# A change to a kernel

A Trainium2 kernel in Tile. Each change is traced through the code before it is run; then its result is given, and at the end why.

## The inputs

From the reference program:

~~~python
D_MODEL = 1024
BATCH = 1
SEQ = 512
DEPTH = 2
GRID_W = 64
CTX_LEN = 256
N_MOD = 9
D_FF = 2816
CONV_DIM = 512
CONV_WIDTH = 31
GDN_HEADS = 4
GDN_DK = 128
GDN_DV = 128
GDN_DIM = GDN_HEADS * GDN_DV
SHORT_CONV = 5
GDN_CHUNK = 64
EVEN_IN = 2 * CONV_DIM + 4 * GDN_DIM + 4 * GDN_HEADS
EVEN_MIX = CONV_DIM + GDN_DIM
S5_DIM = 512
S5_GROUP_CH = 16
S5_GROUPS = S5_DIM // S5_GROUP_CH
S5_STATE = 64
EPS = 1e-6
kernel_name = 'hybrid_conv_deltanet_s5_prefix_trunk'
_first_inputs = setup_inputs
_narrow_inputs = setup_inputs
~~~

The reference program's inputs, by name, type and shape:

~~~text
x: float32 [1, 512, 1024]
c: float32 [1, 1024]
ctx: float32 [1, 256, 1024]
c_ctx: float32 [1024]
w_mod: float32 [2, 1024, 9216]
b_mod: float32 [2, 9216]
norm_g: float32 [2, 3, 1024]
ffn_w13: float32 [2, 2, 1024, 5632]
ffn_w2: float32 [2, 2, 2816, 1024]
final_g: float32 [1024]
e_w_in: float32 [1, 1024, 3088]
e_conv_w: float32 [1, 31, 512]
e_conv_b: float32 [1, 512]
e_cln_g: float32 [1, 512]
e_cln_b: float32 [1, 512]
e_sconv_w: float32 [1, 5, 1536]
e_a_log: float32 [1, 2, 4]
e_dt_bias: float32 [1, 2, 4]
e_onorm_g: float32 [1, 128]
e_w_out: float32 [1, 1024, 1024]
o_w_in: float32 [1, 1024, 512]
o_lam_re: float32 [1, 2, 32, 64]
o_lam_im: float32 [1, 2, 32, 64]
o_log_step: float32 [1, 2, 32]
o_b_re: float32 [1, 2, 32, 64, 16]
o_b_im: float32 [1, 2, 32, 64, 16]
o_c_re: float32 [1, 2, 32, 16, 64]
o_c_im: float32 [1, 2, 32, 16, 64]
o_d: float32 [1, 512]
o_w_out: float32 [1, 512, 2048]
~~~

## The kernel

This version passes the check below. Parts that the changes do not touch are left out, as marked.

~~~python
from contextlib import ExitStack
import concourse.bass as bass
import concourse.tile as tile
from concourse import mybir
from concourse.masks import make_identity
from concourse._compat import with_exitstack
F32 = mybir.dt.float32
F32R = mybir.dt.float32r
I32 = mybir.dt.int32
BF16 = mybir.dt.bfloat16
AF = mybir.ActivationFunctionType
ALU = mybir.AluOpType
P = 128
D = 1024
KD = 8
NX = 512
NCTX = 256
NT = NX + NCTX
FF = 2816
NFC = 22
EPS = 1e-6
STOP = 99
NRAW = 3
# ... lines 24 to 29 stand in the diff
@with_exitstack
def trunk_kernel(
    ctx: ExitStack,
    tc: tile.TileContext,
    x, c, ctxt, c_ctx, w_mod, b_mod, norm_g, ffn_w13, ffn_w2, final_g,
# ... lines 35 to 38 left out
):
    nc = tc.nc
    ctx.enter_context(tc.manual_schedule())
    V, SC, GP = nc.vector, nc.scalar, nc.gpsimd
    pools = {}
    def open_pool(key, side="left", bufs=1, name=None):
        pools[key] = tc.tile_pool(name=name or key, bufs=bufs, side=side)
        return pools[key].__enter__()
    def close_pool(key):
        pools.pop(key).__exit__(None, None, None)
    const = ctx.enter_context(tc.tile_pool(name="const", bufs=1))
    wraw = ctx.enter_context(tc.tile_pool(name="wraw", bufs=NRAW))
    wspl = ctx.enter_context(tc.tile_pool(name="wspl", bufs=NHI))
    psum = ctx.enter_context(tc.tile_pool(name="psum", bufs=7, space=bass.MemoryType.PSUM))
    psum_mod = ctx.enter_context(tc.tile_pool(name="psm", bufs=1, space=bass.MemoryType.PSUM))
    def PS(name):
        return psum.tile([P, 512], F32, tag="ps", name=name)
    ident = const.tile([P, P], F32, name="ident")
    make_identity(nc, ident)
    ones = const.tile([P, P], F32, name="ones")
    nc.vector.memset(ones, 1.0)
    hT = const.tile([P, KD, NT], F32, name="hT")
    XS, CS = slice(0, NX), slice(NX, NT)
    mm = nc.tensor.matmul
    class Load:
        def __init__(self, emit):
            self.emit, self.raw = emit, None
    class Job:
        def __init__(self, load, view, shape, split=True):
            self.load, self.view, self.shape, self.split, self.late, self.slow = load, view, shape, split, False, False
            self.out = None
    def step(fn, *jobs):
        return (fn, list(jobs))
    def run_steps(steps):
        jobs = [j for _, js in steps for j in js]
        for j, before in T["early"]:
# ... lines 75 to 78 left out
        def pump_loads():
            while st["nl"] < len(loads) and st["nl"] < st["freed"] + NRAW:
                ld = loads[st["nl"]]
                ld.raw = wraw.tile([P, 2048], F32, tag="raw", name=f"raw{st['nl']}")
# ... lines 83 to 87 left out
        def advance(js):
            while st["nj"] < len(jobs):
# ... lines 90 to 98 left out
                hi = wspl.tile([P] + list(j.shape), F32R, tag="whi", name=f"wh{st['nj']}")
                lo = wspl.tile([P] + list(j.shape), F32R, tag="wlo", name=f"wl{st['nj']}")
# ... lines 101 to 104 left out
        def rel(n=9):
# ... lines 106 to 110 left out
        for fn, js in steps:
# ... lines 112 to 133 left out
    def interleave(a, b, start, every):
        r, pos = list(a), float(start)
        for z in b:
            r.insert(min(int(pos), len(r)), z)
            pos += every + 1
        return r
    def with_bg(steps, gen, n):
        def wrap(fn):
            def f(*w):
                fn(*w)
                for _ in range(n):
                    next(gen, None)
            return f
        return [(wrap(fn) if any(j.split for j in js) else fn, js) for fn, js in steps]
    NP1 = 121
    par = const.tile([P, NP1], F32, name="par")
    cwT = const.tile([P, 124], F32, name="cwT")
    cs = const.tile([P, KD, 32], F32, name="cs")
    bmc = const.tile([P, 2, 72], F32, name="bmc")
    modc = [const.tile([P, 2, 72], F32, name=f"modc{l}") for l in range(2)]
    gsc = [const.tile([P, 3, 2, KD], F32, name=f"gsc{l}") for l in range(2)]
# ... lines 155 to 161 stand in the diff
    mrow_p = ctx.enter_context(tc.tile_pool(name="mrow", bufs=1))
    np_ = ctx.enter_context(tc.tile_pool(name="norm", bufs=1))
    tmp = ctx.enter_context(tc.tile_pool(name="tmp", bufs=2))
    acc = np_.tile([P, NT + 8], F32, name="acc")
    rst = np_.tile([P, NT + 8], F32, name="rst")
    SAW = 888
    STR = {"x": (XS, 0), "c": (CS, 1)}
    T = {"hold": True, "pend": [], "early": []}
    def pend(*fs):
        T["pend"] += fs
    def pop_pend(at=None):
        while T["pend"] and (at is None or T["pend"][0][0] <= at):
            T["pend"].pop(0)[1]()
    def pop_one():
        if T["pend"]:
            T["pend"].pop(0)[1]()
    def sq_acc(m, s, tag="sq", eng=None):
        n = s.stop - s.start
        if m == 0:
            SC.activation(acc[:, s], hT[:, 0, s], AF.Square)
            return
        sq = tmp.tile([P, SAW if tag == "sa" else NX], F32, tag=tag, name=f"sq{m}")
        SC.activation(sq[:, :n], hT[:, m, s], AF.Square)
        (eng or V).tensor_tensor(acc[:, s], acc[:, s], sq[:, :n], ALU.add)
    def rsqrt_newton(dst, src_ps, scale, n):
        m = tmp.tile([P, NX], F32, tag="rs_m", name="rs_m")[:, :n]
        u = tmp.tile([P, NX], F32, tag="rs_u", name="rs_u")[:, :n]
        SC.activation(dst, src_ps, AF.Abs_reciprocal_sqrt, bias=eps_c, scale=scale)
        V.tensor_scalar(m, src_ps, scale, EPS, ALU.mult, ALU.add)
        V.tensor_tensor(u, dst, dst, ALU.mult)
        V.scalar_tensor_tensor(u, u, -0.5, m, ALU.mult, ALU.mult)
        V.scalar_tensor_tensor(dst, u, 1.5, dst, ALU.add, ALU.mult)
    def stat(z):
        s, i = STR[z]
        n = (s.stop - s.start) // P
# ... lines 197 to 202 stand in the diff
        V.tensor_tensor(u, r, r, ALU.mult)
        V.scalar_tensor_tensor(u, u, -0.5, m, ALU.mult, ALU.mult)
        V.scalar_tensor_tensor(r, u, 1.5, r, ALU.add, ALU.mult)
    def spread(z, keep=True):
        s, i = STR[z]
        n = s.stop - s.start
        pb = PS("rrow")[:, :n]
        for j in range(n // P):
            mm(pb[:, hs(j)], st4[:, i, 0, j:j + 1].to_broadcast([P, P]), ident, start=True, stop=True)
# ... lines 212 to 223 stand in the diff
                SC.copy(rst[:, s], src)
            sh = modc[l][:, v, 3 * i * 8 + k:3 * i * 8 + k + 1]
            if k in lane:
                SC.activation(t, t, AF.Identity, bias=sh)
                SC.activation(hi, t, AF.Copy)
                GP.tensor_tensor(lo, t, hi.bitcast(F32), ALU.subtract)
                if last:
                    last()
                last = None
                yield k
                continue
            SC.activation(hi, t, AF.Identity, bias=sh)
            if last:
                last()
            last = (lambda lo, t, sh, hi: lambda: V.scalar_tensor_tensor(lo, t, sh, hi.bitcast(F32), ALU.add, ALU.subtract))(lo, t, sh, hi)
            yield k
        if last:
            last()
    def normalise(l, i, z, pb=None, lane=(), extra=(), adv=(2,)):
        hi, lo = T["xn" + z]
        extra = list(extra)
# ... lines 245 to 251 left out
    def open_xn(z, side="left"):
        p = open_pool("xn" + z, side=side)
        n = NX if z == "x" else NCTX
        T["xn" + z] = (p.tile([P, KD, n], F32R, name="xnh" + z), p.tile([P, KD, n], F32R, name="xnl" + z))
# ... lines 256 to 258 left out
    def split(hi, lo, src):
        SC.activation(hi, src, AF.Copy)
        V.tensor_tensor(lo, src, hi.bitcast(F32), ALU.subtract)
    def mmk(targets, w, first, last):
        wh, wl = w
        for ps, xh, xl in targets:
            mm(ps, wh, xh, start=first, stop=False)
        for ps, xh, xl in targets:
            mm(ps, wh, xl, start=False, stop=False)
        for ps, xh, xl in targets:
            mm(ps, wl, xh, start=False, stop=last)
    def xk(z, k):
        hi, lo = T["xn" + z]
# ... lines 272 to 312 left out
    def mod_one(l, n):
        res = {}
        def mk(kk):
# ... lines 316 to 318 left out
            def fn(raw):
                if kk == 0:
                    res["ps"] = psum_mod.tile([P, 512], F32, tag="pmod", name=f"mod{l}{n}")
                for a in range(2):
                    for j in range(2):
                        o = 64 * a + 32 * j
                        mm(res["ps"][o:o + 32], cs[:, 2 * kk + a, :], raw[:, a * D + j * 512:a * D + j * 512 + 512],
                           start=(kk == 0), stop=(kk == 3))
                if kk == 3:
                    res["rt"] = rt = mrow_p.tile([P, 512], F32, tag="rt", name=f"rt{l}{n}")
                    SC.copy(rt, res["ps"])
# ... lines 330 to 340 left out
    def mod_steps(l, g):
        nb = 4
        res = {}
        def mk(k):
            def emit(raw):
                nc.sync.dma_start(raw[:, :nb * 512], w_mod[l, k * P:(k + 1) * P, g * 2048:g * 2048 + nb * 512])
            def fn(raw):
                if k == 0:
                    res["ps"] = psum_mod.tile([P, 512], F32, tag="pmod", name=f"mod{l}{g}")
                for j in range(nb):
                    mm(res["ps"][32 * j:32 * j + 32], cs[:, k, :], raw[:, j * 512:(j + 1) * 512],
                       start=(k == 0), stop=(k == KD - 1))
                if k == KD - 1:
                    res["rt"] = rt = mrow_p.tile([P, 512], F32, tag="rt", name=f"rt{l}{g}")
                    SC.copy(rt[:32 * nb], res["ps"][:32 * nb])
# ... lines 356 to 368 left out
    def ffn_steps(l, fi, zf, zt, nxt, parts=PARTS, rest=None):
# ... lines 370 to 374 left out
        def evac(z, gslot, a, b):
            s, _ = STR[z]
# ... lines 377 to 389 left out
        def up(gslot):
            def fn(w):
                ws = [(lambda a: lambda k: (w[0][:, a, k], w[1][:, a, k]))(a) for a in range(2)]
                bk = project(ws, zs, names=["ua", "ub"])
                for z in zs:
                    evac(z, gslot, bk[z][0], bk[z][1])
            return fn
        def resid(m, z, ps, lastpart, eng=None):
            s, v = STR[z]
            V.scalar_tensor_tensor(hT[:, m, s], ps, ml[:, v, gate * 8 + m:gate * 8 + m + 1], hT[:, m, s], ALU.mult, ALU.add)
            if lastpart:
                sq_acc(m, s, "rs_u" if eng else "sq", eng)
        def gk(z, k):
            s, _ = STR[z]
# ... lines 404 to 411 left out
        def down(c0, nk, lastpart):
# ... lines 413 to 415 left out
            def both(q):
                def fn(w):
                    for i in range(0, per, 2):
                        bk = banks([f"d{i}", f"d{i + 1}"], zs)
                        for z in zs:
                            for ii in range(2):
                                for k in range(nk):
                                    mmk([(bk[z][ii], *gk(z, k))], W(w, i + ii, k), k == 0, k == nk - 1)
                                if z == "x":
                                    resid(q * per + i + ii, z, bk[z][ii], False)
                            for ii in range(2 if z == "c" else 0):
                                resid(q * per + i + ii, z, bk[z][ii], False)
                return fn
            def tail(*ws):
                SC.activation(st4[:, 0, 0, 0:1], eps_c, AF.Abs_reciprocal_sqrt)
                z0 = zt[0]
                for m in range(0, KD, 2):
                    bk = banks([f"t{m}", f"t{m + 1}"], z0)[z0]
                    for ii in range(2):
                        for k in range(nk):
                            mmk([(bk[ii], *gk(z0, k))], W(ws[m // per], m % per + ii, k), k == 0, k == nk - 1)
                    for ii in range(2):
                        resid(m + ii, z0, bk[ii], True)
                if len(zt) == 1:
                    T["rel"]()
                    return
                z1, held = zt[1], []
                for m in range(0, KD, 2):
                    bk = banks([f"t{m}", f"t{m + 1}"], z1)[z1]
                    for ii in range(2):
                        for k in range(nk):
                            mmk([(bk[ii], *gk(z1, k))], W(ws[m // per], m % per + ii, k), k == 0, k == nk - 1)
                        if m + ii == 1:
                            stat(z0)
                        if m + ii == 2:
# ... lines 451 to 456 stand in the diff
            if lastpart:
                st.append(step(tail, *jobs))
            else:
                for q in range(nj):
                    st.append(step(both(q), jobs[q]))
        up_jobs = [pair_job(w13, j * P, FF + j * P, P, KD) for j in range(NFC)]
        up_jobs[1].slow = l + fi > 0
        j0 = 0
        for p, nk in enumerate(parts):
            if p == 0:
                st.append(step(up_first, up_jobs[0], up_jobs[1]))
            for j in range(j0 if p else 2, j0 + nk):
                st.append(step(up(j - j0), up_jobs[j]))
# ... lines 470 to 472 left out
    dram = ctx.enter_context(tc.tile_pool(name="dram", bufs=1, space=bass.MemoryType.DRAM))
# ... lines 474 to 487 left out
    hs = lambda h: slice(h * P, (h + 1) * P)
# ... lines 489 to 556 left out
    def even_steps():
        W_in = e_w_in[0]
        def glu_evac(m, z, a, b):
            hb = T["hb"][m % 2]
            s, _ = STR[z]
# ... lines 562 to 583 left out
        def glu(m):
            def fn(w):
                bk = project([(lambda a: lambda k: (w[0][:, a, k], w[1][:, a, k]))(a) for a in range(2)], ("x", "c"))
                held_back()
                sa = tmp.tile([P, SAW], F32, tag="sa", name="gl")[:, :NT]
                for z in "xc":
                    s, _ = STR[z]
                    SC.activation(sa[:, s], bk[z][1], AF.Sigmoid)
                    V.tensor_tensor(sa[:, s], bk[z][0], sa[:, s], ALU.mult)
                nc.sync.dma_start(bass.AP(tensor=hD.tensor, offset=hD[m - 2, 0:1, 15:16].offset, ap=[[HW, P], [79, 8], [1, 64]]),
                                  sa[:, XS].rearrange("p (r w) -> p r w", w=64))
                nc.sync.dma_start(hD[m - 2, :, 647:903], sa[:, CS])
                conv_taps(TAPU)
            return step(fn, pair_job(W_in, m * P, 512 + m * P, P, KD))
        def qkv(q):
            def fn(w):
# ... lines 600 to 631 left out
        def held_back():
            for t in T["sqq"]:
                i, h = t // 4, t % 4
                sq = tmp.tile([P, SAW], F32, tag="sa", name=f"sq{t}")
# ... lines 636 to 651 left out
                ts = tmp.tile([P, 512], F32, tag="rs_m", name="ts")
# ... lines 653 to 658 left out
        def gate(q):
            def fn(w):
                bk = project([(lambda i: lambda k: (w[0][:, k, hs(i)], w[1][:, k, hs(i)]))(i) for i in range(2)], ("x", "c"))
                held_back()
                for i in range(2):
                    sa = tmp.tile([P, SAW], F32, tag="sa", name="sg")
                    SC.activation(sa[:, XS], bk["x"][i], AF.Silu)
                    SC.activation(sa[:, CS], bk["c"][i], AF.Silu)
                    nc.sync.dma_start(sgD[2 * q + i], sa[:, :NT])
                conv_taps(11, tick=tick)
# ... lines 669 to 671 left out
            ab = [tmp.tile([P, 512], F32, tag="rs_u", name="abT") for _ in range(2)]
# ... lines 673 to 768 left out
        def ktok(h):
            def fn():
                to_tokens(T["qk"][:, 4 + h], kD, h)
# ... lines 772 to 779 left out
        for _ in range(2):
# ... lines 781 to 783 left out
    def gdn_ticks():
# ... lines 785 to 798 left out
        WM = [wkp.tile([P, 256], F32, name=f"wm{i}") for i in range(4)]
# ... lines 800 to 817 left out
        def wk(t, d, hp):
            w = WK[t % 2][:, (d * 2 + hp) * 512:(d * 2 + hp) * 512 + 512]
            VV = Vs[d][t % 2][:, hp * 512:hp * 512 + 512]
            bl = lambda l: lev[:, d, l].unsqueeze(1).to_broadcast([P, 2, P])
            return w[:, :256], w[:, 256:], VV, VV[:, :256], VV[:, 256:], bl
        def prep(t, d, hp):
            cp = ORDER[d][t]
            cols = slice(cp * P, (cp + 1) * P)
            col = lambda a, h: a[:, cp * 8 + d * 4 + 2 * hp + h:cp * 8 + d * 4 + 2 * hp + h + 1]
            DT, N, VV, Vv, Vt, bl = wk(t, d, hp)
            Ns = DT
            Pt = Ps[d][t % 2][:, hp * 256:hp * 256 + 256]
            bg = PS("growbc")
            for h in range(2):
                mm(bg[:, hs(h)], col(cst[:, G], h).to_broadcast([P, P]), ident, start=True, stop=True)
            b0 = PS("gq")
            for h in range(2):
                mm(b0[:, h * 256:h * 256 + 256].rearrange("p (a f) -> p a f", a=2),
                   qk[:, 4 + 2 * hp + h, cols], qk[:, 2 * hp + h:2 * hp + h + 5:4, cols], start=True, stop=True)
            for h in range(2):
                V.scalar_tensor_tensor(DT[:, hs(h)], bg[:, hs(h)], col(cst[:, G], h), neg[:, d], ALU.subtract, ALU.min)
            SC.activation(DT, DT, AF.Exp)
            yield
# ... lines 841 to 847 stand in the diff
                o = h * 256
                V.scalar_tensor_tensor(Pt[:, hs(h)], b0[:, o:o + P], col(cst[:, RK], h), DT[:, hs(h)], ALU.mult, ALU.mult)
            GP.tensor_tensor(H2(Ns), H2(N), bl(1), ALU.mult)
            yield
            yield
            yield
            bt = PS("vt")
            for h in range(2):
                nc.tensor.transpose(bt[:, hs(h)], Vv[:, hs(h)], ident)
            SC.copy(Vt, bt[:, :256])
            yield
        def levels(t, d, hp):
            Ns, N, VV, Vv, Vt, bl = wk(t, d, hp)
            Wm = WM[d * 2 + hp]
            for l in range(6):
                w = PS("w")
                for h in range(2):
                    mm(w[:, hs(h)], Ns[:, hs(h)], Vt[:, hs(h)], start=True, stop=True)
                SC.copy(Wm, w[:, :256])
                if l < 5:
# ... lines 868 to 880 stand in the diff
            cols = slice(cp * P, (cp + 1) * P)
            col = lambda a, h: a[:, cp * 8 + d * 4 + h:cp * 8 + d * 4 + h + 1]
            Vv, Pt = Vs[d][t % 2], Ps[d][t % 2]
            S = Sst[d]
            vn = tmp.tile([P, 512], F32, tag="rs_u", name="vn")
            if t > 0:
                Xt = tmp.tile([P, 512], F32, tag="rs_m", name="Xt")
                ks = PS("ks")
                for h in range(4):
                    mm(ks[:, hs(h)], qk[:, 4 + h, cols], S[:, hs(h)], start=True, stop=True)
                for h in range(4):
                    V.scalar_tensor_tensor(Xt[:, hs(h)], ks[:, hs(h)], col(cst[:, NEG], h), vs[d][:, hs(h)], ALU.mult, ALU.add)
                yield
                qs = PS("qs")
                for h in range(4):
                    mm(qs[:, hs(h)], qk[:, h, cols], S[:, hs(h)], start=True, stop=True)
                tq = tmp.tile([P, 512], F32, tag="sq", name="tq")
# ... lines 898 to 906 left out
                vk = tmp.tile([P, 512], F32, tag="rs_m", name="vk")
# ... lines 908 to 940 left out
                    sqo = tmp.tile([P, 512], F32, tag="sq", name="sqo")
# ... lines 942 to 947 left out
        def run(gens, late, after):
            n = 0
            while gens or late:
                if n == after or not gens:
                    gens, late = gens + late, []
# ... lines 953 to 965 left out
        for t in range(-1, 5):
            gens = ([scan(t, d) for d in range(2)] if t >= 0 else []) + [levels(t + 1, *a) for a in four]
# ... lines 968 to 970 left out
        for _ in bg:
            yield
    def merge_ctx():
        close_pool("work")
        open_xn("c")
        hi, lo = T["xnc"]
# ... lines 977 to 989 left out
    def head_out(z, h, chunks, sg):
        hi, lo = T["xn" + z]
# ... lines 992 to 1003 left out
    def merge_x():
        close_pool("mxB")
        open_xn("x")
        hi, lo = T["xnx"]
# ... lines 1008 to 1010 left out
            sg = tmp.tile([P, 512], F32, tag="rs_u", name="sgx")
# ... lines 1012 to 1018 left out
    def side_work(cvs, cp):
        def load(m):
            t = tmp.tile([P, SAW], F32, tag="sa", name="lnc")
            b = bass.AP(tensor=cD.tensor, offset=cD[m].offset, ap=[[CW, P], [79, 8], [1, 64]])
            nc.sync.dma_start(t[:, XS].rearrange("p (r w) -> p r w", w=64), b)
            nc.sync.dma_start(t[:, CS], cD[m, :, 632:888])
            return t
# ... lines 1026 to 1043 left out
        for z in ("x", "c"):
            s, _ = STR[z]
            ps = PS("lnm")[:, :s.stop - s.start]
# ... lines 1047 to 1061 left out
        for z in ("x", "c"):
            s, _ = STR[z]
            n = s.stop - s.start
            ps = PS("lnv")
# ... lines 1066 to 1076 left out
    def out_proj(l, w_dram, z, after):
        s, v = STR[z]
        def mk(q):
            def fn(w):
                bk = project([(lambda i: lambda k: (w[0][:, k, hs(i)], w[1][:, k, hs(i)]))(i) for i in range(2)], (z,))[z]
                pop_one()
                for i in range(2):
                    m = 2 * q + i
                    V.scalar_tensor_tensor(hT[:, m, s], bk[i], modc[l][:, v, 40 + m:41 + m], hT[:, m, s], ALU.mult, ALU.add)
                    sq_acc(m, s, "sa")
                if q == 3:
                    after()
# ... lines 1089 to 1092 left out
    QsD = dram.tile([4, P, 2048], F32, name="QsD")
    CAD = dram.tile([4, P, 2304], F32, name="CAD")
    RTD = dram.tile([4, P, 2, 768], F32, name="RTD")
# ... lines 1096 to 1102 left out
    def s5_build():
        tt = GP.tensor_tensor
        p = open_pool("s5b", side="right")
        slot = lambda nm: p.tile([P, 2304], F32, tag="A", name=nm)
# ... lines 1107 to 1111 left out
        A0 = slot("prm")
# ... lines 1113 to 1164 left out
        for _ in range(7):
# ... lines 1166 to 1240 left out
        for b in range(4):
            col8 = lambda a: a[:, b * 8:b * 8 + 8].rearrange("p (d c) -> p d c", d=2).unsqueeze(3).to_broadcast([P, 2, 4, 16])
            raw = p.tile([P, 2, 128], F32, tag="braw", name="braw")
# ... lines 1244 to 1271 left out
                    qe = tmp.tile([P, NX], F32, tag="rs_m", name="qe")
# ... lines 1273 to 1315 left out
            GP.memset(rt[0][:, :, 0:1], 1.0)
            GP.memset(rt[1][:, :, 0:1], 0.0)
            for lv in range(7):
# ... lines 1319 to 1327 left out
                tt(dst[0], dst[0], t0, ALU.subtract)
                tt(t0, src[1], Wc, ALU.mult)
                tt(dst[1], src[0], Ws, ALU.mult)
                tt(dst[1], dst[1], t0, ALU.add)
                if lv > 2:
                    yield
# ... lines 1334 to 1348 stand in the diff
                nc.sync.dma_start(raw.rearrange("p (k f) -> p k f", k=4), o_w_in[0, half * 512:half * 512 + 512].rearrange("(k p) f -> p k f", p=P))
            return Load(emit)
        v4 = lambda raw: raw.rearrange("p (k f) -> p k f", k=4)
        def fn(*ws):
            pop_pend()
            p = open_pool("s5A", side="right")
# ... lines 1355 to 1362 stand in the diff
                mm(ps, ah, wh, start=(k == 0), stop=False)
                mm(ps, ah, wl, start=False, stop=False)
                mm(ps, al, wh, start=False, stop=(k == KD - 1))
            pss = [PS(f"u{s}")[:96] for s in range(6)]
            for k in range(KD):
                for s in range(6):
                    one(pss[s], s, k)
            for s in range(6):
                SC.copy(Ut[:, :, s], pss[s].rearrange("p (g c) -> p g c", c=16))
            for s in (6, 7):
                ps = PS(f"u{s}")[:96]
                for k in range(KD):
# ... lines 1375 to 1385 stand in the diff
        km = p.tile([P, 8, 128], F32, tag="km", name="km")
# ... lines 1387 to 1393 stand in the diff
        p1 = T["s5C"]
# ... lines 1395 to 1403 stand in the diff
                    pu = PS("pu")
                    for g4 in range(4):
# ... lines 1406 to 1417 stand in the diff
                cs_ = slice(d * 4, d * 4 + 4)
                pb = [PS("qr"), PS("qi")]
                for i in range(2):
                    for q in range(4):
# ... lines 1422 to 1428 stand in the diff
                V.tensor_tensor(Z[0][:, cs_], Z[0][:, cs_], t_[:, cs_], ALU.add)
                V.tensor_tensor(Z[1][:, cs_], pi, cosT[:, cs_], ALU.mult)
                V.tensor_tensor(t_[:, cs_], pr, sinT[:, cs_], ALU.mult)
                V.tensor_tensor(Z[1][:, cs_], Z[1][:, cs_], t_[:, cs_], ALU.subtract)
# ... lines 1433 to 1439 stand in the diff
            a0 = tmp.tile([P, 512], F32, tag="sq", name="a0").rearrange("p (c n) -> p c n", c=8)
            V.tensor_tensor(a0, Z[0][:, :, zs], cosT[:, :, zs], ALU.mult)
            V.tensor_tensor(t2, Z[1][:, :, zs], sinT[:, :, zs], ALU.mult)
            def rev(a):
                e = a[:, 4:8, 63:64]
                return bass.AP(tensor=e.tensor, offset=e.offset, ap=[list(e.ap[0]), list(e.ap[1]), [-1, 64]])
            V.tensor_tensor(X[0][:, 0:4], a0[:, 0:4], t2[:, 0:4], ALU.subtract)
            V.tensor_tensor(rev(X[0]), a0[:, 4:8], t2[:, 4:8], ALU.subtract)
            V.tensor_tensor(a0, Z[0][:, :, zs], sinT[:, :, zs], ALU.mult)
            V.tensor_tensor(t2, Z[1][:, :, zs], cosT[:, :, zs], ALU.mult)
# ... lines 1450 to 1456 stand in the diff
                    mm(pys[g2][:64, q * 128:q * 128 + 128], U[0][:, 2 * q + g2, 32:96], km[:, 2 * q + g2], start=True, stop=False)
                for d, t0 in ((0, 1), (1, 0)):
                    cl = d * 4 + q
                    for i in range(2):
                        for g2 in range(2):
                            rows = slice(g2 * 64, g2 * 64 + 64)
                            mm(pys[g2][:64, q * 128:q * 128 + 128], X[i][rows, cl],
                               CA[rows, i, cl, t0 * 16:t0 * 16 + 128], start=False, stop=(d == 1 and i == 1))
            zt_ = p2.tile([64, 8, 128], F32, tag="zt", name="zt", bufs=1)
            for g2 in range(2):
                SC.activation(zt_.rearrange("p s (q g h) -> p g q s h", q=4, g=2)[:, g2],
                              pys[g2][:64].rearrange("p (q s h) -> p q s h", q=4, s=8), AF.Gelu_apprx_tanh)
            yield
            pz = PS("pz")
            for s in range(8):
                nc.tensor.transpose(pz[:, s * 64:s * 64 + 64], zt_[:, s], ident[:64, :64])
# ... lines 1473 to 1493 stand in the diff
            def fn(w):
                zh, zl = T["z"]
                for i in range(2):
                    m = 2 * j + i
                    pa, pg = PS(f"sa{m}"), PS(f"sg{m}")
                    for a, ps in ((1, pg), (0, pa)):
                        for k in range(4):
                            mmk([(ps, zh[:, k], zl[:, k])], (w[0][:, a, k, hs(i)], w[1][:, a, k, hs(i)]), k == 0, k == 3)
                    t = tmp.tile([P, SAW], F32, tag="sa", name=f"sgl{m}")
                    SC.activation(t[:, XS], pg, AF.Sigmoid)
                    V.tensor_tensor(t[:, XS], pa, t[:, XS], ALU.mult)
                    hv = hT[:, m, XS].rearrange("p (n s) -> p s n", s=8)
                    V.scalar_tensor_tensor(hv, t[:, XS].rearrange("p (s n) -> p s n", s=8), modc[1][:, 0, 40 + m:41 + m], hv, ALU.mult, ALU.add)
                    sq_acc(m, XS)
                if j == 3:
                    after()
            return step(fn, pair_job(W, j * 256, D + j * 256, 256, 4))
# ... lines 1511 to 1514 left out
        SC.dma_start(fg, bass.AP(tensor=final_g.tensor, offset=final_g.offset, ap=[[0, P], [1, D]]))
# ... lines 1516 to 1557 left out
    def head_par():
# ... lines 1559 to 1564 left out
        pb = PS("pb")
# ... lines 1566 to 1585 left out
    def nxt_norm(l, i):
        def f(z, pb, extra, release):
            if extra:
                extra[3] = (lambda e: lambda: (e(), release()))(extra[3])
            normalise(l, i, z, pb, LANE if extra else (), extra, (1, 4) if extra else ())
        return f
# ... lines 1592 to 1597 left out
    def program():
        S = []
# ... lines 1600 to 1628 left out
        ticks = [step(start, mj)] + [step(lambda: next(g, None)) for _ in range(NTICK)] + [step(lambda: [None for _ in g] and None)]
        ms = m_steps(0, (3,)) + mod_one(0, 8) + m_steps(1, range(3))
        m3, m8 = m_steps(1, (3,)), mod_one(1, 8)
        S += interleave(ticks[:8], ms[:2], 1, 0.4) + interleave(ticks[8:], ms[2:], 0, 1.7)
        oc = out_proj(0, e_w_out[0], "c", proj_after("c", nxt_norm(0, 2)))
        ox = out_proj(0, e_w_out[0], "x", proj_after("x", nxt_norm(0, 2)))
        lt = [step(lambda: next(T["run"], None)) for _ in range(NLAST)]
        S += [call(merge_ctx), call(lambda: T.update(run=T["last"]()))]
        S += lt[:3] + oc[:1] + lt[3:] + [call(merge_load)] + oc[1:2] + [call(merge_x)] + oc[2:3] + [call(merge_heads)] + oc[3:] + ox
        if STOP == 2:
            return S + [call(pop_pend)] + [call(close_pool, "xnx"), call(close_pool, "xnc")]
        S += [call(open_g)]
        build = s5_build()
        f1 = ffn_steps(0, 1, ("c", "x"), zs, nxt_norm(1, 0), rest=zs)
        up = uproj_step()
        up[1][1].slow = True
        f2 = ffn_steps(1, 0, zs, zs, nxt_norm(1, 1) if STOP == 4 else nxt_u)
# ... lines 1646 to 1662 stand in the diff
            return S + [call(pop_pend), call(close_pool, "gt"), call(close_pool, "xnx")]
        f3 = ffn_steps(1, 1, ("x",), ("x",), None)
        T["early"] += [(f3[0][1][0], m8[0][1][0]), (f3[0][1][1], m8[1][1][0])]
        S += m8[:1] + [call(pop_one)] + m8[1:3] + [call(pop_one)] + m8[3:4] + f3[:1] + m8[4:] + f3[1:]
        S += [call(pop_pend), call(close_pool, "gt"), call(close_pool, "xnx")]
# ... lines 1668 to 1696 left out
def kernel(**inputs):
# ... lines 1698 to 1704 left out
    for name in _INS:
        a = _np.ascontiguousarray(inputs[name])
        arrays[f"in_{name}_dram"] = a
        args.append(nc.dram_tensor(f"in_{name}_dram", a.shape, _mybir.dt.from_np(a.dtype), kind="ExternalInput").ap())
    for i, (shape, dtype) in enumerate(_OUTS):
        dt = _mybir.dt.from_np(_np.dtype(dtype))
        args.append(nc.dram_tensor(f"out_{i}_dram", shape, dt, kind="ExternalOutput").ap())
    for name, a in _constants().items():
        arrays[f"in_{name}_dram"] = a
        args.insert(-1, nc.dram_tensor(f"in_{name}_dram", a.shape, _mybir.dt.float32, kind="ExternalInput").ap())
# ... lines 1715 to 1718 left out
~~~

## The check

Each version is built for the chip and then run in the instruction-level simulator with its race detector on. The run must end, and the outputs must be finite and agree with the reference within bounds. A version can fail by a data race, a semaphore race, a deadlock, NaN or inf, wrong values, a read of memory that it has not written, or a refusal by the build. The simulator fills memory that was never written with NaN and refuses most reads of bytes that still belong to an earlier tile. Tile gives a tile its slot at its first write; tiles of one tag take their slots in the order in which the code first writes them, while other ready work may be reordered; a deadlock over slots is found when the kernel is built.

## Change 1, to the kernel above

~~~diff
--- before.py
+++ after.py
@@ -24,6 +24,7 @@
 NHI = 2
 PARTS = [2, 4, 4, 4, 4, 4]
 NTICK = 83
+S5ORDER = "A0 B0 A1 m m B1 C0 m A2 D0 B2 C1 m A3 D1 B3 m C2 m D2 m C3 D3"
 LANE = (2, 4)
 TAPU = 6
 NLAST = 6
@@ -155,7 +156,7 @@
     pick = const.tile([P, 4], F32, name="pick")
     id4 = ident.rearrange("p (a j c) -> p a j c", a=2, j=2)[:, :, :, 0:2]
     V.tensor_tensor(pick.rearrange("p (j v) -> p j v", j=2), id4[:, 0], id4[:, 1], ALU.add)
-    st4 = const.tile([P, 2, 3, 4], F32, name="st4")
+    st4 = const.tile([P, 2, 4, 4], F32, name="st4")
     eps_c = const.tile([P, 1], F32, name="eps_c")
     V.memset(eps_c, EPS)
     NORM_O, CONVB_O, CLNG_O, CLNB_O, ONORM_O, SCONV_O = 0, 48, 52, 56, 60, 61
@@ -197,6 +198,10 @@
         ps = PS("rms")
         for j in range(n):
             mm(ps[:, j:j + 1], acc[:, s.start + j * P:s.start + j * P + P], ones[:, 0:1], start=True, stop=True)
+        stat_fin(z, ps[:, :n])
+    def stat_fin(z, ps):
+        s, i = STR[z]
+        n = (s.stop - s.start) // P
         r, m, u = (st4[:, i, q, :n] for q in range(3))
         SC.activation(r, ps[:, :n], AF.Abs_reciprocal_sqrt, bias=eps_c, scale=1.0 / D)
         V.tensor_scalar(m, ps[:, :n], 1.0 / D, EPS, ALU.mult, ALU.add)
@@ -212,12 +217,12 @@
         if keep:
             SC.copy(rst[:, s], pb)
         return pb
-    def modulated(l, i, work, pb=None, lane=()):
+    def modulated(l, i, work, pb=None, lane=(), tag="sq"):
         last = None
         pb = dict(pb or {})
         for z, k, hi, lo in work:
             s, v = STR[z]
-            t = tmp.tile([P, NX], F32, tag="rs_m" if k in lane else "sq", name=f"nt{k}")[:, :s.stop - s.start]
+            t = tmp.tile([P, NX], F32, tag="rs_m" if k in lane else tag, name=f"nt{k}")[:, :s.stop - s.start]
             src = pb.pop(z, None)
             V.scalar_tensor_tensor(t, hT[:, k, s], gsc[l][:, i, v, k:k + 1], rst[:, s] if src is None else src, ALU.mult, ALU.mult)
             if src is not None:
@@ -451,6 +456,9 @@
                             pb = spread(z0, keep=False)
                     held += bk
                 T["rel"](1)
+                if getattr(nxt, "own", False):
+                    nxt(z0, pb, held, resid, lambda: T["rel"]())
+                    return
                 nxt(z0, pb, [(lambda m: lambda: resid(m, z1, held[m], True, GP))(m) for m in range(KD)], lambda: T["rel"]())
                 pend(((1, 2), lambda: stat(z1)), ((1, 4), lambda: nxt(z1, spread(z1, keep=False), (), lambda: None)))
             jobs = [down_job(c0, nk, q) for q in range(nj)]
@@ -841,7 +849,7 @@
             for h in range(2):
                 o = h * 256
                 V.scalar_tensor_tensor(N[:, hs(h)], b0[:, o + P:o + 2 * P], col(sc[:, BRK2], h), DT[:, hs(h)], ALU.mult, ALU.mult)
-            E = V if t == 0 and hp == 0 else GP
+            E = V
             E.tensor_tensor(H2(Vv), H2(N), bl(0), ALU.mult)
             E.tensor_tensor(H2(Vv), ident.unsqueeze(1).to_broadcast([P, 2, P]), H2(Vv), ALU.subtract)
             for h in range(2):
@@ -868,13 +876,17 @@
                     GP.tensor_tensor(H2(Ns), H2(N), bl(l + 2), ALU.mult)
                 yield
                 b = PS("b")
-                n = 512 if l < 5 else 256
+                s_ = 2 << l
+                na = 2 if l < 5 else 1
+                half = lambda a, z: a.rearrange("p (b t e) -> p b t e", t=2, e=s_)[:, :, z]
                 for h in range(2):
-                    mm(b[:, hs(h)], Wm[:, hs(h)], Vv[:, hs(h)], start=True, stop=True)
+                    mm(b[:, h * 64:h * 64 + 64], Wm[:, hs(h)], half(Vv[:, hs(h)], 1 - d), start=True, stop=True)
                 if l < 5:
                     for h in range(2):
-                        mm(b[:, hs(2 + h)], Vv[:, hs(h)], Wm[:, hs(h)], start=True, stop=True)
-                V.tensor_tensor(VV[:, :n], VV[:, :n], b[:, :n], ALU.subtract)
+                        mm(b[:, 128 + h * 64:192 + h * 64], Vv[:, hs(h)], half(Wm[:, hs(h)], d), start=True, stop=True)
+                e = half(VV, 1 - d)
+                va = bass.AP(tensor=e.tensor, offset=e.offset, ap=[list(e.ap[0]), [256 + (2 * d - 1) * s_, na], [2 * s_, 128 // s_], [1, s_]])
+                V.tensor_tensor(va, va, b[:, :128 * na].rearrange("p (a b e) -> p a b e", a=na, e=s_), ALU.subtract)
                 yield
         def scan(t, d):
             cp = ORDER[d][t]
@@ -1334,15 +1346,36 @@
             GP.dma_start(RTD[b].rearrange("p i n -> p (i n)"), A_[:, :1536])
             yield
         close_pool("s5b")
-    def nxt_u(z, pb, extra, release):
-        if extra:
-            for key in ("gt", "xnx", "xnc"):
-                close_pool(key)
-            p = open_pool("xnu")
-            hi, lo = T["u"] = (p.tile([P, KD, NT], F32R, name="uh"), p.tile([P, KD, NT], F32R, name="ul"))
-            for q in "xc":
-                T["xn" + q] = (hi[:, :, STR[q][0]], lo[:, :, STR[q][0]])
-        nxt_norm(1, 1)(z, pb, extra, release)
+    def nxt_u(z, pb, held, resid, release):
+        for key in ("gt", "xnx", "xnc"):
+            close_pool(key)
+        p = open_pool("xnu")
+        hi, lo = T["u"] = (p.tile([P, KD, NT], F32R, name="uh"), p.tile([P, KD, NT], F32R, name="ul"))
+        gx, gc = (modulated(1, 1, [(q, k, hi[:, k, STR[q][0]], lo[:, k, STR[q][0]]) for k in range(KD)], {q: b}, (), tag)
+                  for q, b, tag in (("x", pb, "sq"), ("c", None, "rs_m")))
+        next(gx)
+        T["adv"]()
+        next(gx)
+        ps = PS("rms8")
+        for m in range(KD):
+            resid(m, "c", held[m], False)
+            sq = tmp.tile([P, NX], F32, tag="rs_u", name=f"sq{m}")
+            SC.activation(sq[:, :NCTX], hT[:, m, CS], AF.Square)
+            for j in range(2):
+                mm(ps[:, j * 8 + m:j * 8 + m + 1], sq[:, hs(j)], ones[:, 0:1], start=True, stop=True)
+        release()
+        V.tensor_reduce(st4[:, 1, 3, 0:2], ps[:, :16].rearrange("p (j m) -> p j m", j=2), mybir.AxisListType.X, ALU.add)
+        stat_fin("c", st4[:, 1, 3, 0:2])
+        next(gx)
+        T["adv"]()
+        spread("c")
+        next(gc)
+        next(gc)
+        for g in [q for _ in range(6) for q in (gx, gc)]:
+            next(g, None)
+        for g in (gx, gc):
+            next(g, None)
+    nxt_u.own = True
     def uproj_step():
         def u_load(half):
             def emit(raw):
@@ -1355,8 +1388,8 @@
             T["Ut"] = Ut = p.tile([96, 32, 8, 16], F32, name="Ut")
             T["perm"] = p.tile([96, 2, 96], F32, name="perm")
             SC.dma_start(T["perm"], k_perm.rearrange("d a b -> a d b"))
-            T["s5C"] = open_pool("s5C", side="right")
-            T["s5in"] = s5_load1(0, SC), *s5_load2(0, SC)
+            T["s5C"] = open_pool("s5C", side="right", bufs=2)
+            T["s5in"] = s5_loads(0, SC)
             def one(ps, s, k):
                 wh, wl = ws[k // 4][0][:, k % 4], ws[k // 4][1][:, k % 4]
                 ah, al = T["u"][0][:, k, s:NT:8], T["u"][1][:, k, s:NT:8]
@@ -1375,11 +1408,7 @@
                     one(ps, s, k)
                 SC.copy(Ut[:, :, s], ps.rearrange("p (g c) -> p g c", c=16))
         return step(fn, Job(u_load(0), v4, (4, 512)), Job(u_load(1), v4, (4, 512)))
-    def s5_load1(b, q):
-        Qs = T["s5C"].tile([P, 2, 8, P], F32, tag="Qs", name="Qs")
-        q.dma_start(Qs.rearrange("p i c f -> p (i c f)"), QsD[b])
-        return Qs
-    def s5_load2(b, q):
+    def s5_loads(b, q):
         p = T["s5C"]
         CA = p.tile([P, 2, 8, 144], F32, tag="CA", name="CA")
         q.dma_start(CA.rearrange("p i c f -> p (i c f)"), CAD[b])
@@ -1387,7 +1416,7 @@
         for rr in range(8):
             q.dma_start(km[rr * 16:rr * 16 + 16], MD[b, :, :, (7 - rr) * 16:(7 - rr) * 16 + 128].rearrange("g c f -> c g f"))
         return CA, km
-    def s5_ticks():
+    def s5_blocks():
         close_pool("xnu")
         p = open_pool("s5z")
         T["z"] = zh, zl = (p.tile([P, 4, NX], F32R, name="zh"), p.tile([P, 4, NX], F32R, name="zl"))
@@ -1395,9 +1424,10 @@
         p2 = open_pool("s5D", side="right", bufs=2)
         Ut, perm = T["Ut"], T["perm"]
         def block(b):
-            Qs = s5_load1(b, nc.sync) if b else T["s5in"][0]
+            q = nc.sync if b else SC
             RT = p2.tile([P, 2, 8, 96], F32, tag="RT", name="RTt")
-            (nc.sync if b else SC).dma_start(RT.rearrange("p i c n -> p i (c n)"), RTD[b])
+            q.dma_start(RT.rearrange("p i c n -> p i (c n)"), RTD[b])
+            CA, km = s5_loads(b, q) if b else T["s5in"]
             U = [p2.tile([P, 8, 96], F32, tag=f"U{d}", name=f"U{d}") for d in range(2)]
             for d in range(2):
                 for kk in range(2):
@@ -1406,12 +1436,12 @@
                         g = b * 8 + kk * 4 + g4
                         mm(pu[:, g4 * 96:g4 * 96 + 96], Ut[:, g].rearrange("p s c -> p (s c)"), perm[:, d], start=True, stop=True)
                     SC.copy(U[d][:, kk * 4:kk * 4 + 4], pu[:, :384].rearrange("p (g n) -> p g n", n=96))
-                yield
+            yield
+            Qs = T["Qs"].rearrange("p (i c f) -> p i c f", i=2, c=8)
             rho = tmp.tile([P, SAW], F32, tag="sa", name="rho")[:, :768].rearrange("p (c n) -> p c n", c=8)
             GP.tensor_copy(rho, s5c[:, b * 8:b * 8 + 8].unsqueeze(2).to_broadcast([P, 8, 96]))
             GP.memset(rho[:, :, 0:1], 0.0)
-            CA, km = s5_load2(b, nc.sync) if b else T["s5in"][1:]
-            Z = [p1.tile([P, 8, 96], F32, tag=f"Z{i}", name=f"Z{i}") for i in range(2)]
+            Z = [p2.tile([P, 8, 96], F32, tag=f"Z{i}", name=f"Z{i}", bufs=1) for i in range(2)]
             t_ = tmp.tile([P, SAW], F32, tag="sa", name="t_")[:, :768].rearrange("p (c n) -> p c n", c=8)
             cosT, sinT = RT[:, 0], RT[:, 1]
             for d in range(2):
@@ -1422,7 +1452,6 @@
                         for g2 in range(2):
                             mm(pb[i][g2 * 64:g2 * 64 + 64, q * 96:q * 96 + 96], Qs[:, i, d * 4 + q, g2 * 64:g2 * 64 + 64],
                                U[d][:, 2 * q + g2], start=True, stop=True)
-                yield
                 pr, pi = (a[:, :384].rearrange("p (c n) -> p c n", n=96) for a in pb)
                 V.tensor_tensor(Z[0][:, cs_], pr, cosT[:, cs_], ALU.mult)
                 V.tensor_tensor(t_[:, cs_], pi, sinT[:, cs_], ALU.mult)
@@ -1433,7 +1462,6 @@
             fl = lambda a: a.rearrange("p c n -> p (c n)")
             for i in range(2):
                 V.tensor_tensor_scan(fl(Z[i]), fl(rho), fl(Z[i]), 0.0, ALU.mult, ALU.add)
-            yield
             zs = slice(31, 95)
             X = [tmp.tile([P, 512], F32, tag=("rs_m", "rs_u")[i], name=f"Xs{i}").rearrange("p (c n) -> p c n", c=8) for i in range(2)]
             t2 = t_[:, :, 0:64]
@@ -1450,7 +1478,6 @@
             V.tensor_tensor(X[1][:, 0:4], a0[:, 0:4], t2[:, 0:4], ALU.add)
             V.tensor_tensor(rev(X[1]), a0[:, 4:8], t2[:, 4:8], ALU.add)
             yield
-            yield
             pys = [PS("py0"), PS("py1")]
             for q in range(4):
                 for g2 in range(2):
@@ -1473,21 +1500,26 @@
             SC.activation(zh[:, b], pz, AF.Copy)
             V.tensor_tensor(zl[:, b], pz, zh[:, b].bitcast(F32), ALU.subtract)
             yield
+        return [block(b) for b in range(4)]
+    def s5_steps(more):
         gens = []
-        nb = 0
-        n = 0
-        while gens or nb < 4:
-            if nb < 4 and n % 4 == 0:
-                gens.append(block(nb))
-                nb += 1
-            for g in list(gens):
-                if next(g, "end") == "end":
-                    gens.remove(g)
-            n += 1
-            yield
-        close_pool("s5D")
-        close_pool("s5C")
-        close_pool("s5A")
+        def stage(b, ch):
+            def load(raw):
+                nc.sync.dma_start(raw, QsD[b])
+            def fn(*raw):
+                if not gens:
+                    gens.extend(s5_blocks())
+                if raw:
+                    T["Qs"] = raw[0]
+                next(gens[b], None)
+            return step(fn, *([Job(Load(load), lambda raw: raw, None, split=False)] if ch == "B" else []))
+        def end():
+            for key in ("s5D", "s5C", "s5A"):
+                close_pool(key)
+        r, more = [], list(more)
+        for z in S5ORDER.split():
+            r += [more.pop(0) for _ in range(min(len(more), 1))] if z == "m" else [stage(int(z[1]), z[0])]
+        return r + more + [step(end)]
     def glu_steps(after):
         W = o_w_out[0]
         def mk(j):
@@ -1646,17 +1678,13 @@
         S += with_bg(f1, build, 2)
         if STOP == 3:
             return S + [call(pop_pend)] + [call(close_pool, "gt"), call(close_pool, "xnx"), call(close_pool, "xnc")]
-        S += with_bg(f2, build, 2)
-        S += [step(lambda: [None for _ in build] and None)]
+        S += with_bg(f2[:-2], build, 2) + [step(lambda: [None for _ in build] and None)] + f2[-2:]
         if STOP == 4:
             S += [call(close_pool, "gt")]
         if STOP == 4:
             return S + [call(pop_pend)] + [call(close_pool, "xnx"), call(close_pool, "xnc")]
-        T["early"] += [(j, m3[0][1][0]) for j in up[1]]
-        S += m3[:1] + [up]
-        h = s5_ticks()
-        ticks = [step(lambda: next(h, None)) for _ in range(30)] + [step(lambda: [None for _ in h] and None)]
-        S += interleave(ticks, m3[1:], 1, 0.5)
+        S += [up]
+        S += s5_steps(m3)
         S += glu_steps(proj_after("x", nxt_norm(1, 2)))
         S += [call(close_pool, "s5z"), call(open_xn, "x"), call(open_g)]
         if STOP == 5:
~~~

### Trace

1. The hunks, in order.
   - `S5ORDER` is new.
   - `st4` grows from 3 to 4 rows.
   - `stat` is split into `stat` and `stat_fin`, and `modulated` takes a `tag`.
   - `tail` hands `held` and `resid` to an `own` successor.
   - `prep` always uses V.
   - `levels` computes half of the columns and subtracts through a hand-built `va`.
   - `nxt_u` is rewritten, with a PSUM tile `rms8`.
   - `s5C` gets `bufs=2` and loses `Qs` and `Z`. `Z` goes to `s5D` with `bufs=1`, and `Qs` arrives as a raw weight slot.
   - `block` has four segments, ordered by `s5_steps`.
   - The build generator is drained before `f2[-2:]`, and the `m3` placement changes.

2. `st4[:, 1, 3, 0:2]` needs row 3, which now exists. `stat_fin` receives `ps[:, :n]` and slices it again to the same n. It uses rows 0..2, so its input in row 3 is not overwritten.

3. `prep`: `E = V` writes `Vv` from `N`, `lev` and `ident`, all in SBUF. Of the operands in this stretch only `b0` is in PSUM, and it appears only in the V operations around it. Legal, and the data dependencies are unchanged.

4. `levels`: does the half update hit the right columns? `DT[p,f]` is built from G[f]-G[p], so for d=0 the kept entries have p<f, if `neg` masks that side (its lines are left out). `b` is Wm.T @ Vv with Wm = Ns.T @ Vt, hence V Ns V. Its nonzero columns are those of Ns, the second half of each 2s block: index 1-d = 1. The transposed product has its nonzero columns in the first half, index d. For d=1 both swap.

5. Addresses, l=0: s_=2, `e` starts at 2 for d=0. `va` has dims [256-2, 2], [4, 64], [1, 2]. With a=0 it covers 2,3,6,7.. up to 255; with a=1 it starts at 256, half 0 of Vt. For d=1, e starts at 0 and a=1 starts at 258, half 1. Middle, l=3: s_=16, 8 blocks of stride 32. Last, l=5: s_=64, na=1, two blocks of stride 128, columns 64..127 and 192..255 for d=0. On the PSUM side, V's product takes columns 0..127 (64 per head) and Vt's 128..255, which matches `(a b e)`. All dims stay within one partition, inside the 512-wide slice `VV`. Three free dims also appear in the passing `tt` operands shaped [P, 2, 4, 16].

6. The matmul's moving operand is [P, b, e] while its output is a flat [P, 64]. Both hold 64 elements per partition. Passing code reshaped the output for `gq`; whether the builder insists on that is not printed and the Trainium skill does not say. It remains a residual doubt. The four `start=True` groups share one bank, but each is a single matmul, and the skill's PSUM page says a first matmul clears bits, not data. Nothing accumulates afterwards.

7. `nxt_u`: does each generator finish? `gx` advances 3 times, then 6 in the loop: eight yields plus the end, where the last `lo` is written. `gc` advances 2+6 = 8, and the closing `next(g, None)` runs its last write. All k in 0..7 are covered. Tag "sq" (2 slots): t for k+1 needs t of k-1, whose last read was issued during k. Tag "rs_m" behaves the same for `gc`, and `rs_u` holds only the transient squares.

8. Is rst for c written before `gc`? `spread("c")` copies it first, after `stat_fin("c")` sets row 0. `rst[:, XS]` is copied inside the first `gx` step. `resid` updates hT c before each square, and `gc` starts after all eight. The sums: column j*8+m of `rms8` is one matmul each, 16 written, and the reduce reads exactly 16 over m.

9. PSUM slots: 7. Live allocations are held pairs (if `banks`, left out, packs two 256-wide outputs per bank), `rms`, `pb` and `rms8`. In order: h0, rms, h1, pb, h2, h3, rms8 = 7; the eighth, spread c, takes rms's slot, and rms was last read in `stat_fin`. No cycle. The argument order of the new `tensor_reduce` is not verifiable from the printed lines.

10. Could the `QsD[b]` raw load be issued before the build generator writes it? `pump_loads` runs at most 3 beyond `freed`. At the drain step, the loads ahead are the last up job, the tail jobs, and the two `up` loads before B0's. With at least two tail jobs (`ws[m // per]`), B0 is sixth. The drain precedes B0's load, so the write is traced first. The shapes are [P, 2048] on both sides, and 2*8*128 = 2048 in the view.

11. Block segments: A (RT, CA, km, U), B (through X), C (pys, zt), D (pz). Four `next` calls each.
   - `U[0]`, CA and km have 2 slots and are last read in C; `U[1]` is last read in B. A2 follows C0, and A3 follows C1.
   - RT is last read in B. A2 follows B0, and A3 follows B1.
   - X has 2 slots, live from B to C. B2 follows C0, and B3 follows C1.
   - `zt` has 1 slot. C1 follows D0, C2 follows D1, and C3 follows D2.
   - `Z`, `rho`, `t_` and `a0` die inside B.

   `m` steps run while both X pairs are live (B3 m C2). Their printed tiles are `rt` in `mrow` and `pmod`; lines 356 to 368 are left out.

12. Space, since s5 is tight. Visible const tiles: 512+512+24576+484+496+1024+576+1152+384+16+128+4 = 29864. Then wraw 24576, wspl at (4,512) 32768, norm 6208, mrow 2048, tmp 7104+12288 = 19392. Sum 114856. New s5: s5A 17152, s5C 26624, s5D 12288+12288+4096+6144 = 34816, s5z 16384 = 94976. Total 209832, against about 208 KiB. The slack is about 3,000 bytes for the unprinted consts. The old peak of the s5 phase, at `uproj`, was 17152+27648+49152 = 93952, so that phase grows by 1024 bytes. It fits on the printed lines.

13. Pool order: `s5b` closes by the drain at the latest, before `s5A` opens on the right. `xnu` closes in A0 before `s5z`. The end step closes s5D, s5C, s5A in stack order, after D3. `pop_pend` in `uproj` no longer needs the c statistics, since `nxt_u` produced them all.

14. Weighing: no certain fault was found. The riskiest new access is the subtraction through `va`, closed by `[256 + (2 * d - 1) * s_, na]` agreeing with halves 1-d and d. Next is the prefetched `QsD` read, closed by the drain placed before `f2[-2:]`. Residual risk is a build refusal, from the 1 KiB growth or the operand shapes. The forecast is that the version passes.

Verdict before the run: it passes the check (chance of passing: 77 in 100).

### Result

The version passed the check.

## Why change 1 passed

A near version deadlocked:

~~~text
DeadlockException: Deadlock detected!
Tile nt1_19627 (needed by I-19628, InstTensorScalarPtr from kernel.py::226) is waiting for a slot of tag 'sq' of pool 'tmp' (bufs=2); all of that tag's slots are held by nt0_19624, nt2_19610.
Tile raw186_19937 (needed by I-19938, InstDMACopy from kernel.py::350) is waiting for a slot of tag 'raw' of pool 'wraw' (bufs=3); all of that tag's slots are held by raw183_19289, raw184_19557, raw185_19618.
If the tiles on a line above must be live at the same time, raise bufs= for their tag or give some of them another tag.
  line 1742, in kernel: with _tile.TileContext(nc) as tc:
~~~

From that version to this one (the hunks that bear on the fault; 14 others are left out):

~~~diff
--- before.py
+++ after.py
@@ -217,10 +218,10 @@
             SC.copy(rst[:, s], pb)
         return pb
-    def modulated(l, i, work, pb=None, lane=()):
+    def modulated(l, i, work, pb=None, lane=(), tag="sq"):
         last = None
         pb = dict(pb or {})
         for z, k, hi, lo in work:
             s, v = STR[z]
-            t = tmp.tile([P, NX], F32, tag="rs_m" if k in lane else "sq", name=f"nt{k}")[:, :s.stop - s.start]
+            t = tmp.tile([P, NX], F32, tag="rs_m" if k in lane else tag, name=f"nt{k}")[:, :s.stop - s.start]
             src = pb.pop(z, None)
             V.scalar_tensor_tensor(t, hT[:, k, s], gsc[l][:, i, v, k:k + 1], rst[:, s] if src is None else src, ALU.mult, ALU.mult)
@@ -1347,6 +1352,6 @@
         p = open_pool("xnu")
         hi, lo = T["u"] = (p.tile([P, KD, NT], F32R, name="uh"), p.tile([P, KD, NT], F32R, name="ul"))
-        gx, gc = (modulated(1, 1, [(q, k, hi[:, k, STR[q][0]], lo[:, k, STR[q][0]]) for k in range(KD)], {q: b})
-                  for q, b in (("x", pb), ("c", None)))
+        gx, gc = (modulated(1, 1, [(q, k, hi[:, k, STR[q][0]], lo[:, k, STR[q][0]]) for k in range(KD)], {q: b}, (), tag)
+                  for q, b, tag in (("x", pb, "sq"), ("c", None, "rs_m")))
         next(gx)
         T["adv"]()
~~~

The easiest break is in `nxt_u`, where two `modulated` generators run interleaved. Each yields with its newest `t` still owed a read by the deferred `last`, which is issued only after that generator has written its next `t`. One generator alone therefore needs both slots of a `tmp` tag (bufs=2).

In the near version both used "sq". Three `next(gx)` calls left nt2 held. The first `next(gc)` took the other slot with nt0. The second then had to write nt1 before the `last` that reads nt0, while the read of nt2 stood in a later advance of `gx`. The message says exactly this: nt1 waits for 'sq', held by nt0 and nt2. The 'raw' line, with raw186 waiting, is likely a consequence.

Here `(("x", pb, "sq"), ("c", None, "rs_m"))` together with `tag="rs_m" if k in lane else tag` gives each stream two slots of its own. The squares between them use "rs_u", so nothing printed there competes. The rule, that a first write needs a slot whose earlier reads do not wait on it, comes from the message and the check's slot rule.

The trace in hindsight. The forecast was right. Step 7 decided it: it gave `gx` "sq" and `gc` "rs_m", and showed that t for k+1 needs only the slot of t for k-1. It did not ask what a shared tag would do, and step 14 ranked `va` as the riskiest access instead. Recounted: `gc` is called 9 times and `gx` 10, of which the ninth ends it and the tenth does nothing; 209832 bytes, B0's load sixth, all slot orders in step 11. Step 9 rested on the left-out `banks`, step 10 on the left-out `advance` and `rel`, step 4 on the unseen mask, and step 12 on unprinted constants. The pass settles, for the build and simulator, the blocked moving operand against a flat output, the `tensor_reduce` arguments and the space. Behaviour on a chip was not run.

To carry over. Under `tc.manual_schedule()`, when generators that defer a tile's last read past the next tile's first write are interleaved, count the tiles each holds at its yield, plus the one it writes next, against the bufs of every tag they share.
